# A change to a kernel

A Trainium2 kernel in raw Bass. Each change is traced through the code before it is run; then its result is given, and at the end why.

## The inputs

From the reference program:

~~~python
D_MODEL = 1024
BATCH = 1
SEQ = 512
DEPTH = 2
CHUNK = 64
MEM_LEN = 256
N_MIXERS = 2
N_A = (DEPTH + 1) // 2
N_B = DEPTH // 2
D_LRU = D_MODEL // 2
LRU_BLOCKS = 8
LRU_BLK = D_LRU // LRU_BLOCKS
CONV_WIDTH = 4
LRU_C = 8.0
FOX_HEADS = 8
FOX_HD = 64
FOX_WIDTH = FOX_HEADS * FOX_HD
Q_BLOCK = 128
XA_HEADS = 4
XA_HD = 128
XA_WIDTH = XA_HEADS * XA_HD
D_FF = 4 * D_MODEL
EPS = 1e-6
NEG_INF = -1e30
D_RWKV = D_MODEL // 2
HEAD_SIZE = 64
N_HEADS = D_RWKV // HEAD_SIZE
D_DECAY_LORA = max(32, int(round(1.8 * D_MODEL ** 0.5 / 32)) * 32)
D_AAA_LORA = max(32, int(round(1.8 * D_MODEL ** 0.5 / 32)) * 32)
D_MV_LORA = max(32, int(round(0.7 * D_MODEL ** 0.5 / 32)) * 32)
D_GATE_LORA = max(32, int(round(0.6 * D_MODEL ** 0.8 / 32)) * 32)
D_POOL = D_MODEL // 2
POOL_WINDOWS = (2, 4, 8, 16)
N_POOL_GROUPS = len(POOL_WINDOWS)
POOL_GROUP = D_POOL // N_POOL_GROUPS
D_FF_2 = ((8 * D_MODEL // 3 + 255) // 256) * 256
N_IN = N_SHIFT + D_POOL + 2 * D_MODEL
def setup_inputs(seed=0):
    out = dict(first_inputs(seed))
    for name, value in second_inputs(seed + 1).items():
        if name != "x":
            out[name + "_2"] = value
    return out
def setup_inputs(seed=0):
    import zlib
    import numpy as np
    out = dict(_drawn_inputs(seed))
    spreads = {}
    factors = {'norm_mem': 8.0,
     'xa_q_gain': 8.0,
     'xa_k_gain': 8.0,
     'b_rgate': 8.0,
     'b_igate': 8.0,
     'fox_q_gain': 8.0,
     'fox_k_gain': 8.0,
     'norm1_g_2': 3.423,
     'v_down_2': 5.148,
     'mu_v_2': 8.0,
     'w_up_2': 8.0,
     'a0_2': 8.0,
     'a_up_2': 3.713,
     'v0_2': 41.435,
     'v_up_2': 5.525,
     'k_k_2': 35.336,
     'k_a_2': 5.481,
     'r_k_2': 2.855,
     'lnx_g_2': 7.761,
     'lnx_b_2': 64.0,
     'pool_scale_2': 5.754,
     'norm2_g_2': 7.276}
    for name, (base, spread) in spreads.items():
        noise = np.random.default_rng([zlib.crc32(name.encode()), seed]).standard_normal(out[name].shape)
        drawn = base * np.exp(spread * noise) if base else spread * noise
        out[name] = __import__('jax').numpy.asarray(drawn.astype(out[name].dtype))
    for name, factor in factors.items():
        out[name] = (out[name] * factor).astype(out[name].dtype)
    return out
~~~

## The kernel

This version passes the check below. Parts that the changes do not touch are left out, as marked.

~~~python
from contextlib import ExitStack
import concourse.bass as bass
from concourse import mybir
F32 = mybir.dt.float32
F32R = mybir.dt.float32r
ALU = mybir.AluOpType
ACT = mybir.ActivationFunctionType
AX = mybir.AxisListType
P = 128
D = 1024
T = 512
KT = D // P
NT = T // P
MEM = 256
# ... lines 15 to 17 left out
FOX_H = 8
# ... lines 19 to 21 left out
SLAB = 256
# ... lines 23 to 29 left out
ADA_COLS = 192
N_MOD = 6 * D
# ... lines 32 to 56 left out
class Plan:
    def __init__(self):
        self.job = {}
        self.slab = {}
# ... lines 61 to 63 left out
    def add(self, *key):
        assert key not in self.job, key
        self.job[key] = self.n
        self.n += 1
    def slab_jobs(self, name, layer, s, blocks):
        self.slab[name, layer, s] = len(self.last)
# ... lines 70 to 72 left out
    def lin(self, name, layer, slabs, blocks=2):
        for s in range(slabs):
            self.slab_jobs(name, layer, s, blocks)
    def mixed(self, name, layer, slabs, blocks, other, other_layer, first):
        for s in range(slabs):
            self.slab_jobs(name, layer, s, blocks)
            if s == 0:
                for i in range(4):
                    self.add(other, other_layer, first + i)
# ... lines 82 to 89 left out
    def walk(self):
# ... lines 91 to 96 left out
        for l in range(2):
            self.add("ms", 2 * l)
# ... lines 99 to 119 stand in the diff
            self.add("ms", 2 * l + 1)
# ... lines 121 to 129 stand in the diff
                self.lin("vl", l, 1, 1)
            self.slab_jobs("r2", l, 0, 2)
# ... lines 132 to 197 left out
    def mark(self, ins):
        self.n += 1
        ins.then_inc(self.sem, 1)
# ... lines 201 to 203 left out
    def settle(self):
        self.eng.wait_ge(self.sem, self.n)
def program(nc, d, out):
    plan = Plan()
    J = plan.job
    VEC = vector_rows()
    ctx = ExitStack()
    with ctx:
# ... lines 212 to 221 left out
        vec = sb("vec", [P, 3 * P])
# ... lines 223 to 225 left out
        mean_128 = sb("mean_128", [P, P])
        mean_64 = sb("mean_64", [P, P])
        sum_64 = sb("sum_64", [P, P])
        ones = sb("ones", [P, 8])
# ... lines 230 to 239 left out
        mod = sb("mod", [P, 2, 48])
        gmod = sb("gmod", [P, 4, 8])
# ... lines 242 to 244 left out
        gq8 = sb("gq8", [P, 2])
# ... lines 246 to 251 left out
        ho = sb("ho", [P, 2 * KT * T])
        e = ExitStack()
        mh = sb("mh", [P, KT, T], F32R, e)
        ml = sb("ml", [P, KT, T], F32R, e)
        e.close()
        mo = sb("mo", [P, 2 * KT * T])
        REST = 16 * 1024
        rest = sb("rest", [P, REST])
        def carve(buf, off, *shape):
            n = 1
            for x in shape:
                n *= x
            assert off + n <= buf.shape[1], (off, shape)
            v = buf[:, off:off + n]
            names = "abcd"[:len(shape)]
            if len(shape) == 1:
                return v
            return v.rearrange(f"p ({' '.join(names)}) -> p {' '.join(names)}",
                               **{k: s for k, s in zip(names, shape)})
        B = 4 * T
# ... lines 272 to 285 left out
        ada_acc = carve(rest, B + 9 * T + 2 * KT * ADA_COLS, N_MOD)
        mK = [carve(rest, B, 4, MEM), carve(rest, 0, 4, MEM)]
        mV = [carve(rest, B + 2 * T, MT_, T), carve(rest, 2 * T, MT_, T)]
        XQ = carve(rest, B + 4 * T, 4, T)
        o = B + 8 * T
        U = carve(rest, o, 4, T + 3)
        G = carve(rest, o + B + 12, 4, T)
        UC = carve(rest, o + 2 * B + 12, 4, T)
        WR = carve(rest, o + 3 * B + 12, 4, P)
        WI = carve(rest, o + 3 * B + 12 + T, 4, P)
        RB = carve(ho, 0, 4, T)
        IB = carve(ho, B, 4, T)
        DB = carve(ho, 2 * B, 4, T)
# ... lines 299 to 311 stand in the diff
        GL = carve(rest, o, 2, T)
        ST = carve(rest, o + 2 * T, 3, 4, HD)
# ... lines 314 to 333 left out
        mixed = [K2[:, t, :] for t in range(4)] + [A2[:, t, :] for t in range(4)]
# ... lines 335 to 337 left out
        def S(name):
            if name not in made:
                made[name] = ctx.enter_context(nc.semaphore(name))
            return made[name]
# ... lines 342 to 347 left out
        s_aug = S("decay_rows_landed")
# ... lines 349 to 357 left out
        ada_done = S("ada_done")
        block = ctx.enter_context(nc.Block())
        def V(name, i=0, rows=P):
            c = VEC[name][0] + i
            return vec[0:rows, c:c + 1]
        def bank(job):
            return psum[:, job % BANKS, :]
        def half(x):
            return x[:, None, :]
        def ready(eng, job, more=0):
            eng.wait_ge(written, job + 1 + more)
        def evacuated(eng, job, more=0):
            eng.wait_ge(bank_read[job % BANKS], job // BANKS + 1 + more)
# ... lines 371 to 384 left out
        def _(sp):
            sp.dma_start(x_tok, d["x"][0].rearrange("(t p) f -> p t f", p=P)).then_inc(s_x, 16)
            sp.dma_start(mem_tok, d["mem"][0].rearrange("(t p) f -> p t f", p=P)).then_inc(s_mem, 16)
            def cols(w):
                return w.rearrange("(k p) n -> p k n", p=P)
            def slab(g, src, K=KT, n=SLAB, more=0):
                if g >= 2:
                    sp.wait_ge(raw_used, g - 1 + more)
                sp.dma_start(raw[:, g % 2, 0:K, 0:n], src).then_inc(landed[g % 2], 16)
            def lin(name, layer, w, col, slabs=2):
                for s in range(slabs):
                    slab(plan.slab[name, layer, s], cols(w)[:, :, col + s * SLAB:col + (s + 1) * SLAB])
            for l in range(2):
# ... lines 398 to 412 stand in the diff
                    for i in range(4):
                        slab(g0 + i, cols(d["w_mlp_in"][l])[:, :, bass.ds(c * D + i * SLAB, SLAB)], more=8 * c)
# ... lines 415 to 453 left out
            sp.wait_ge(s_out, 16 * NT)
        @block.gpsimd
        def _(pool):
# ... lines 457 to 504 left out
            pool.sem_inc(hid_done, 2)
            pool.sem_inc(ada_done, 16)
            per = N_MOD // ADA_COLS // CHUNKS1
            for l in range(2):
                if l:
# ... lines 510 to 515 stand in the diff
                for c in loop(pool, CHUNKS1):
                    for s in range(per):
                        pool.wait_ge(ada_done, 8 * (n0 + s) + 8 + c * (8 * per))
# ... lines 519 to 531 left out
        def _(act):
            q = Seq(act, S("act_seq"))
            def hi(g, c=0, slabs=0, last=None, jobs=0):
                if g >= len(plan.last):
                    return
                act.wait_ge(landed[g % 2], 16 * (g // 2 + 1) + 8 * slabs * c)
                if g >= 2:
                    act.wait_ge(written, (plan.last[g - 2] if last is None else last) + 1 + jobs * c)
                act.activation(whi[:, g % 2, :, :], raw[:, g % 2, :, :], ACT.Copy).then_inc(hi_done, 1)
            def free(ins, job):
                ins.then_inc(bank_read[job % BANKS], 1)
            def evac(name, layer, dest, slabs=range(2), n=T, func=ACT.Copy):
                for s in slabs:
                    hi(plan.slab[name, layer, s] + 1)
                    for b in range(2):
                        j = J[name, layer, s, b]
                        ready(act, j)
                        free(act.activation(dest(2 * s + b), bank(j)[:, 0:n], func), j)
            def evac_tokens(name, layer, dest, tiles, slabs=range(2)):
                for s in slabs:
                    hi(plan.slab[name, layer, s] + 1)
                    for b in range(tiles):
                        j = J[name, layer, s, b]
                        ready(act, j)
                        free(act.activation(dest[:, b, s * SLAB:(s + 1) * SLAB], bank(j)[:, 0:SLAB], ACT.Copy), j)
# ... lines 557 to 571 left out
            def squares(sq, tiles):
                for i, x in enumerate(tiles):
                    act.activation(sq[:, i, :], x, ACT.Square).then_inc(S("head_sq"), 1)
            def roots(rs, l, first, n=T):
                for i in range(4):
                    j = J["hn", l, first + i]
# ... lines 578 to 584 stand in the diff
                            ready(act, J[name + "_t", l, i - 2])
                        for s, (dst, src, scale) in enumerate(parts(i)):
# ... lines 587 to 590 left out
                    if 1 <= i <= units:
                        j = J[name + "_t", l, i - 1]
                        ready(act, j)
                        if i >= 3:
# ... lines 595 to 604 stand in the diff
                act.dma_start(vrows[c % P:c % P + n, c // P, :], src).then_inc(s_vec, 16)
# ... lines 606 to 637 left out
            act.activation(cact[:, :], vec[:, VEC["c_2"][0]:VEC["c_2"][0] + 8], ACT.Silu).then_inc(S("c_act"), 1)
# ... lines 639 to 652 left out
            for l in range(2):
                norm_squares(2 * l)
                if l == 0:
                    for i in range(4):
                        evacuated(act, J["memT", i])
                    for m in range(2):
                        for t in range(KT):
                            act.activation(mh[:, t, m * MEM:(m + 1) * MEM], memT[:, t, :], ACT.Copy,
                                           scale=V("norm_mem", 8 * m + t)).then_inc(S("mem_hi"), 1)
                norm_root(2 * l)
                norm_hi(2 * l)
                if l == 0:
# ... lines 665 to 667 left out
                    squares(m_sq, [mK[0][:, t, :] for t in range(4)])
                    evac_tokens("memv", 0, mV[0], MT_, [0])
# ... lines 670 to 729 stand in the diff
                    def fox_o(i, p):
                        h, t = i // NT, i % NT
# ... lines 732 to 734 left out
                def xa_parts(i):
                    b = bank(J["xa_s", l, i])
                    return [(a_p[:, i % 2, s * MEM:(s + 1) * MEM], b[:, s * MEM:(s + 1) * MEM], float(P) ** -0.5)
# ... lines 738 to 743 stand in the diff
                norm_root(2 * l + 1)
                norm_hi(2 * l + 1)
                g0, j0, n0 = plan.slab["up", (l, 0), 0], J["up", (l, 0), 0, 0], 32 * l
                for c in loop(act, CHUNKS1):
                    for i in range(8):
                        hi(g0 + i + 1, c, 8, j0 + 2 * i - 1, 16)
                        for b in range(2) if i < 4 else ():
# ... lines 751 to 755 left out
                            act.activation(mh[:, m, :], f_t[:, m % 2, :], ACT.Square).then_inc(hid_hi, 1)
            for l in range(2):
# ... lines 758 to 870 left out
                def gated(i, g0, j0, n0, c):
# ... lines 872 to 878 left out
                    for b in range(2):
                        m, j = 2 * i + b, j0 + 4 * i + 2 + b
                        evacuated(act, j, 3 * c)
                        act.activation(mh[:, m, :], f_v[:, m % 2, :], ACT.Copy).then_inc(hid_hi, 1)
# ... lines 883 to 900 left out
        def _(dve):
            q = Seq(dve, S("dve_seq"))
            def free(ins, job):
                ins.then_inc(bank_read[job % BANKS], 1)
            def f32(x):
                return x.bitcast(F32)
            def lo(g, more=0):
                if g >= len(plan.last):
                    return
                dve.wait_ge(hi_done, g + 1 + more)
                dve.tensor_tensor(wlo[:, g % 2, :, :], raw[:, g % 2, :, :], f32(whi[:, g % 2, :, :]), ALU.subtract)\
                   .then_inc(raw_used, 1)
            def lows(name, layer, slabs):
                for s in slabs if type(slabs) is list else range(slabs):
                    lo(plan.slab[name, layer, s] + 1)
            def norm(ni, gain, shift=None, between=None):
# ... lines 917 to 928 left out
                for t in range(KT + 1):
                    if t < KT:
                        if 3 <= t and ni < 8:
                            dve.wait_ge(S("norm_lo"), 8 * ni + t - 2)
                        if ni < 8:
                            dst = n_val[:, t % 3, :]
                        else:
                            dst = o_val[:, t, :]
                        dve.scalar_tensor_tensor(dst, xT[:, t, :], gain(t), n_rstd, ALU.mult, ALU.mult)\
                           .then_inc(S("norm_val"), 1)
                    if t >= 1 and ni < 8:
                        s = t - 1
                        dve.wait_ge(S("norm_hi"), 8 * ni + s + 1)
                        if shift:
                            b = mod[:, shift[0], shift[1] + s:shift[1] + s + 1]
                            dve.scalar_tensor_tensor(hl[:, s, :], n_val[:, s % 3, :], b, f32(hh[:, s, :]),
                                                     ALU.add, ALU.subtract).then_inc(S("norm_lo"), 1)
# ... lines 946 to 948 left out
            def head_norm(rs, l, first, i, parts, n=T):
                evacuated(dve, J["hn", l, first + i])
                q.mark(dve.reciprocal(rs[:, i, 0:n], rs[:, i, 0:n]))
                q.settle()
                for out, x, gain, r in parts:
                    ins = dve.scalar_tensor_tensor(out, x, gain, rs[r, i, 0:n], ALU.mult, ALU.mult)
                ins.then_inc(S("head_done"), 1)
            every = slice(0, P)
            def softplus_tail(x, e, s, u, p, dst, scale):
# ... lines 958 to 972 left out
                q.settle()
# ... lines 974 to 981 stand in the diff
                        c = 2 * (i % 2)
                        ready(dve, j)
                        src = bank(j)[:, 0:parts * n].rearrange("p (a n) -> p a n", a=parts)
# ... lines 985 to 990 left out
                    if 1 <= i <= units:
# ... lines 992 to 996 left out
                        for s in range(parts):
# ... lines 998 to 1007 stand in the diff
                    free(dve.tensor_tensor(xT[:, t, :], xT[:, t, :], bank(j), ALU.add), j)
# ... lines 1009 to 1023 left out
            dve.tensor_tensor(tiny[:, 2, 0:4], tiny[:, 4, 0:4], vec[:, c:c + 4], ALU.max).then_inc(S("lam_abs"), 1)
# ... lines 1025 to 1033 left out
            for l in range(2):
                def mem_lo():
                    for m in range(2):
                        for t in range(KT):
                            ms = slice(m * MEM, (m + 1) * MEM)
                            dve.wait_ge(S("mem_hi"), 8 * m + t + 1)
                            dve.scalar_tensor_tensor(ml[:, t, ms], memT[:, t, :], V("norm_mem", 8 * m + t),
                                                     f32(mh[:, t, ms]), ALU.mult, ALU.subtract).then_inc(S("mem_lo"), 1)
                def x_tiles(t):
                    return [(XQ[:, t, :], XQ[:, t, :], V("xa_q_gain", l), every)]
# ... lines 1044 to 1060 stand in the diff
                            q.mark(dve.tensor_scalar(UC[:, t, :], U[:, t, 0:T], V("conv_w", t), V("conv_b", t), ALU.mult, ALU.add))
                        for j in range(1, 4):
                            q.settle()
                            for t in ts:
                                ins = dve.scalar_tensor_tensor(UC[:, t, :], U[:, t, j:j + T], V("conv_w", 4 * j + t),
                                                               UC[:, t, :], ALU.mult, ALU.add)
                                if j < 3:
# ... lines 1068 to 1099 stand in the diff
                        dve.memset(x[HD:HD + 2, :, :], 1.0).then_inc(S("decay_rows_one"), 1)
# ... lines 1101 to 1136 stand in the diff
                        at = (slice(a, a + HD), h // 2, slice(t * P, (t + 1) * P))
                        return ml[at], mh[at], p[a:a + HD, 0:P]
                    attention("fox", l, 4 * FOX_H, 8, lambda i: (1, P * (i % NT + 1)), 1.0, None, fox_o)
                def xa_o(i, p):
# ... lines 1141 to 1146 stand in the diff
                        j = J["wo", l, s, b]
# ... lines 1148 to 1153 left out
                for c in loop(dve, CHUNKS1):
                    for i in range(8):
# ... lines 1156 to 1158 left out
                        for k in range(KT):
# ... lines 1160 to 1162 left out
                            else:
                                dve.wait_ge(ada_done, a0 + 8 * i + k + 64 * c)
                                ins = dve.scalar_tensor_tensor(acc, w, cact[:, k:k + 1], acc, ALU.mult, ALU.add)
                            ins.then_inc(ada_done, 1)
                        for b in range(2):
                            m, j = 2 * i + b, j0 + 2 * i + b
                            if i < 4:
# ... lines 1170 to 1175 left out
                                dve.tensor_tensor(ml[:, m, :], f_v[:, m % 2, :], f32(mh[:, m, :]), ALU.subtract)\
                                   .then_inc(hid_done, 1)
# ... lines 1178 to 1195 stand in the diff
                    shifted[0] += 1
                    dve.wait_ge(S("shift_own"), SHIFT_TILES * l + shifted[0])
# ... lines 1198 to 1219 left out
                dve.tensor_tensor(SG, C2, SG, ALU.subtract).then_inc(S("cum_decay"), 1)
                before_tiles(1, "k2", 1, K2)
                evacuated(dve, J["k2", l, 1, 1])
                for t in range(4):
                    dve.tensor_scalar(KK[:, t, :], K2[:, t, :], V("k_k_2", 4 * l + t), None, ALU.mult).then_inc(S("kk_raw"), 1)
# ... lines 1225 to 1236 left out
                dve.sem_inc(S("kk_done"), 1)
# ... lines 1238 to 1387 left out
                        dve.tensor_tensor(mixed[2 * p + b], BON[:, b, :], BON[:, 2 + b, :], ALU.add).then_inc(S("mixed"), 1)
# ... lines 1389 to 1398 left out
                def gated(i, g0, j0, n0, c):
# ... lines 1400 to 1407 left out
                    for b in range(2):
                        m = 2 * i + b
                        dve.wait_ge(hid_hi, n0 + m + 1 + 8 * c)
                        dve.tensor_tensor(ml[:, m, :], f_v[:, m % 2, :], f32(mh[:, m, :]), ALU.subtract).then_inc(hid_done, 1)
# ... lines 1412 to 1436 left out
        def _(pe):
            todo = [0]
            def start(*key, c=0, jobs=0):
                j = J[key]
                assert j == todo[0], (key, j, todo)
                todo[0] += 1
                if j >= BANKS:
                    pe.wait_ge(bank_read[j % BANKS], j // BANKS + (jobs // BANKS) * c)
                return bank(j)
            def done(ins):
                ins.then_inc(written, 1)
# ... lines 1448 to 1451 left out
            def linear(name, layer, s, operand, K=KT, blocks=2, n=T, before=None, c=0, slabs=0, jobs=0):
                g = plan.slab[name, layer, s]
                pe.wait_ge(raw_used, g + 1 + slabs * c)
                xh, xl = operand
                for b in range(blocks):
                    p = start(name, layer, s, b, c=c, jobs=jobs)
                    for k in range(K):
                        if before and b == 0:
                            before(k)
                        w = (slice(0, P), g % 2, k, slice(b * P, (b + 1) * P))
                        ins = three(p[:, 0:n], whi[w], wlo[w], xh[:, k, 0:n], xl[:, k, 0:n], k == 0, k == K - 1)
                    done(ins)
            def linear_tokens(name, layer, s, operand, tiles):
# ... lines 1465 to 1480 left out
            def normed(ni):
                return lambda k: pe.wait_ge(S("norm_lo"), 8 * ni + k + 1)
            def head_means(l, first, m, sq, n=T):
                for i in range(4):
# ... lines 1485 to 1490 stand in the diff
                        done(scores(i, start(name + "_s", l, i)))
                    if 1 <= i <= units:
                        pe.wait_ge(S("att_probs"), base + i)
# ... lines 1494 to 1510 left out
            for i in range(4):
# ... lines 1512 to 1515 left out
                        ins = pe.transpose(p[:, a:a + P], mem_tok[:, s, (2 * i + t) * P:(2 * i + t + 1) * P], ident[:, :])
                done(ins)
# ... lines 1518 to 1523 stand in the diff
                    for s in range(2):
                        linear("memk", 0, s, mem_operand[0], n=MEM)
# ... lines 1526 to 1559 stand in the diff
                        n = P * (t + 1)
                        a = HD + 2
                        pe.matmul(p[:, 0:n], qaug[0:a, hd, t * P:(t + 1) * P], kaug[0:a, hd, 0:n], start=True, stop=False)
# ... lines 1563 to 1575 left out
                pe.wait_ge(S("head_done"), 8 if l == 0 else 24)
# ... lines 1577 to 1594 left out
                def mixer_out(k):
                    if k >= 4:
                        evacuated(pe, J["xa_o", l, 2 * (k - 4) + 1])
                    elif l == 0:
                        pe.wait_ge(S("lru_lo"), 1)
# ... lines 1600 to 1605 left out
                for c in loop(pe, CHUNKS1):
                    for s in range(4):
                        linear("up", (l, 0), s, h, before=normed(2 * l + 1) if s == 0 else None, c=c, slabs=8, jobs=16)
                    for s in range(4):
# ... lines 1610 to 1622 stand in the diff
                    linear("vl", l, 0, h, blocks=1)
# ... lines 1624 to 1652 left out
                for m in range(NT):
# ... lines 1654 to 1679 left out
                    pe.wait_ge(S("inv_start"), 4 * (NT * l + m) + 4)
# ... lines 1681 to 1840 left out
~~~

## The check

Each version is built for the chip and then run in the instruction-level simulator with its race detector on. The run must end, and the outputs must be finite and agree with the reference within bounds. A version can fail by a data race, a semaphore race, a deadlock, NaN or inf, wrong values, a read of memory that it has not written, or a refusal by the build. The simulator fills memory that was never written with NaN and refuses most reads of bytes that still belong to an earlier tile. The race detector takes semaphore waits and drains, with what follows from them, as order. Queue order serves between TensorE's matmuls and transposes, except in the row-tile case below; on another engine it does not order a compute instruction's write after an earlier compute instruction's read, whatever the distance. It also counts as data races, when nothing orders them, two engines on one PSUM bank and 32-partition quadrant, reads included; two matmuls from different row tiles of one tiling mode into one bank and quadrant; and two Pool instructions in which different Q7 cores both read or both write the same 16 partitions, the cores being counted from each operand's start partition. A wait on an engine's compute instruction covers its earlier compute instructions. Most reads of SBUF or PSUM bytes last written under another tensor's name are refused, padding included.

## Change 1, to the kernel above

~~~diff
--- before.py
+++ after.py
@@ -99,21 +99,21 @@
             if l == 0:
                 self.lin("memk", 0, 2)
                 self.mixed("memv", 0, 2, 2, "hn", 0, 0)
-                for name in ("u", "gate", "xq"):
-                    self.lin(name, l, 2)
+                self.lin("u", 0, 2)
+                self.lin("xq", 0, 2)
+                self.mixed("gate", 0, 2, 2, "hn", 0, 4)
                 for t in range(4):
                     self.add("rgate", t)
                     self.add("igate", t)
-                self.mixed("memk", 1, 2, 2, "hn", 0, 4)
+                self.lin("memk", 1, 2)
                 self.lin("memv", 1, 2)
             else:
-                self.mixed("q", l, 2, 2, "hn", 1, 0)
-                self.mixed("k", l, 2, 2, "hn", 1, 4)
-                self.mixed("v", l, 2, 4, "hn", 1, 8)
+                self.add("mod", 0)
                 self.lin("f", l, 1, 1)
-                self.lin("xq", l, 2)
-                for i in range(4):
-                    self.add("hn", l, 12 + i)
+                self.mixed("xq", l, 2, 2, "hn", 1, 0)
+                self.mixed("q", l, 2, 2, "hn", 1, 4)
+                self.mixed("k", l, 2, 2, "hn", 1, 8)
+                self.mixed("v", l, 2, 4, "hn", 1, 12)
                 self.attend("fox", l, 4 * FOX_H)
             self.attend("xa", l, 2 * XA_H)
             self.lin("wo", l, 4)
@@ -121,9 +121,10 @@
             for c in range(CHUNKS1):
                 self.lin("up", (l, c), 4)
                 self.lin("down", (l, c), 4)
-            self.add("mod", l)
         for l in range(2):
             self.add("ms", 4 + 2 * l)
+            if l == 0:
+                self.add("mod", 1)
             self.lin("lat", l, 1)
             self.lin("gl1", l, 1, 1)
             if l:
@@ -299,13 +300,13 @@
         vtok = carve(rest, o, NT, T)
         qaug = carve(rest, o + B, FOX_H, T)
         kaug = carve(rest, o + B + FOX_H * T, FOX_H, T)
-        fbuf = carve(ho, 3 * B, 4, T)
+        fbuf = carve(rest, o, 4, T)
+        fwork = carve(rest, B + 4 * T, 2, T)
         a_p = carve(ho, 2 * B, 2, T)
         a_t = carve(ho, 2 * B + 2 * T, 2, T)
         m_sq = carve(rest, o + 3 * B + 12 + 2 * T, 4, MEM)
         m_rs = carve(rest, o + 3 * B + 12 + 4 * T, 4, MEM)
-        x_sq = carve(ho, 3 * B, 4, T)
-        x_rs = carve(rest, o + 3 * B + 12 + 2 * T, 4, T)
+        x_sq = carve(rest, o + 3 * B + 12 + 2 * T, 4, T)
         h_sq, h_rs, qraw, kraw = (carve(mo, i * B, 4, T) for i in range(4))
         R2, K2, A2, KK, BON = (carve(rest, (1 + i) * B, 4, T) for i in range(5))
         o = 6 * B
@@ -398,15 +399,15 @@
                 if l == 0:
                     lin("memk", 0, d["w_mem_kv"][0], 0)
                     lin("memv", 0, d["w_mem_kv"][0], T)
-                    for i, name in enumerate(("u", "gate", "xq")):
+                    for i, name in ((0, "u"), (2, "xq"), (1, "gate")):
                         lin(name, l, d["w_in_a"][0], i * T)
                     lin("memk", 1, d["w_mem_kv"][1], 0)
                     lin("memv", 1, d["w_mem_kv"][1], T)
                 else:
+                    slab(plan.slab["f", l, 0], cols(d["w_in_b"][0])[:, :, 3 * T:3 * T + P], n=P)
+                    lin("xq", l, d["w_in_b"][0], 3 * T + FOX_H)
                     for i, name in enumerate(("q", "k", "v")):
                         lin(name, l, d["w_in_b"][0], i * T)
-                    slab(plan.slab["f", l, 0], cols(d["w_in_b"][0])[:, :, 3 * T:3 * T + P], n=P)
-                    lin("xq", l, d["w_in_b"][0], 3 * T + FOX_H)
                 lin("wo", l, d["w_out"][l], 0, 4)
                 g0 = plan.slab["up", (l, 0), 0]
                 for c in loop(sp, CHUNKS1):
@@ -510,6 +511,13 @@
                     pool.wait_ge(S("decay_rows"), 2)
                     pool.dma_start(qaug[HD:HD + 1, :, :], fbuf[0:FOX_H, 0, :]).then_inc(s_aug, 16)
                     pool.dma_start(kaug[HD + 1:HD + 2, :, :], fbuf[0:FOX_H, 1, :]).then_inc(s_aug, 16)
+                else:
+                    pool.wait_ge(S("lru_a"), 1)
+                    pool.tensor_tensor(DB, RB, RB, ALU.mult).then_inc(S("lru_a2"), 1)
+                    evacuated(pool, J["igate", 3])
+                    pool.tensor_tensor(IB, IB, UC, ALU.mult).then_inc(S("lru_iu"), 1)
+                    pool.wait_ge(S("lru_scan"), 4)
+                    pool.tensor_tensor(UC, UC, G, ALU.mult).then_inc(S("lru_y"), 1)
                 ready(pool, J["ms", 2 * l + 1])
                 w = d["ada_w_2"][l].rearrange("(k p) n -> p k n", p=P)
                 n0 = l * CHUNKS1 * per
@@ -578,7 +586,7 @@
                     ready(act, j)
                     free(act.activation(rs[:, i, :], bank(j)[:, 0:n], ACT.Sqrt, bias=epst[:, 0:1]), j)
             def attention(name, l, units, base, parts, cols, o):
-                for i in range(units + 2):
+                for i in range(units + 3):
                     if i < units:
                         act.wait_ge(S("att_max"), base + i + 1)
                         if i >= 2:
@@ -595,10 +603,10 @@
                             ready(act, J[name + "_o", l, i - 3])
                         n = cols(i - 1)
                         free(act.activation(a_t[:, (i - 1) % 2, 0:n], bank(j)[:, 0:n], ACT.Copy), j)
-                    if i >= 2:
-                        j = J[name + "_o", l, i - 2]
+                    if i >= 3:
+                        j = J[name + "_o", l, i - 3]
                         ready(act, j)
-                        dst, src = o(i - 2, bank(j))
+                        dst, src = o(i - 3, bank(j))
                         act.activation(dst, src, ACT.Copy).then_inc(S("att_hi"), 1)
             def rows(name, src):
                 c, n = VEC[name]
@@ -670,60 +678,66 @@
                     roots(m_rs, 0, 0, MEM)
                     evac_tokens("memv", 0, mV[0], MT_, [1])
                     evac("u", l, lambda t: U[:, t, 3:T + 3])
-                    evac("gate", l, lambda t: G[:, t, :], func=ACT.Gelu_apprx_tanh)
                     evac("xq", l, lambda t: XQ[:, t, :])
+                    for i in range(4):
+                        evacuated(act, J["xq", l, i // 2, i % 2])
+                    act.wait_ge(S("head_done"), 4)
+                    squares(x_sq, [XQ[:, t, :] for t in range(4)])
+                    evac("gate", l, lambda t: G[:, t, :], [0], func=ACT.Gelu_apprx_tanh)
+                    hi(plan.slab["gate", l, 1] + 1)
+                    roots(x_sq, 0, 4)
+                    for b in range(2):
+                        j = J["gate", l, 1, b]
+                        ready(act, j)
+                        free(act.activation(G[:, 2 + b, :], bank(j), ACT.Gelu_apprx_tanh), j)
                     for t in range(4):
                         for dst, name, b in ((RB, "rgate", "b_rgate"), (IB, "igate", "b_igate")):
                             j = J[name, t]
                             ready(act, j)
                             free(act.activation(dst[:, t, :], bank(j), ACT.Sigmoid, bias=V(b, t)), j)
-                    for i in range(4):
-                        evacuated(act, J["xq", l, i // 2, i % 2])
-                    squares(x_sq, [XQ[:, t, :] for t in range(4)])
                     act.wait_ge(S("lru_loga"), 4)
                     act.activation(U[:, :, 0:T], RB, ACT.Tanh, scale=-1.0).then_inc(S("lru_tanh"), 1)
                     act.wait_ge(S("lru_tanh"), 1)
                     act.activation(RB, RB, ACT.Exp).then_inc(S("lru_a"), 1)
                     evac("memk", 1, lambda t: mK[1][:, t, :], [0], MEM)
-                    roots(x_rs, 0, 4)
                     act.wait_ge(S("lru_1ma2"), 1)
                     act.activation(U[:, :, 0:T], U[:, :, 0:T], ACT.Sqrt).then_inc(S("lru_root"), 1)
                     evac("memk", 1, lambda t: mK[1][:, t, :], [1], MEM)
                     evac_tokens("memv", 1, mV[1], MT_)
-                    act.wait_ge(S("lru_y"), 1)
-                    act.activation(mh[:, 0:4, :], UC, ACT.Copy).then_inc(S("lru_hi"), 1)
                 else:
                     for i in range(4):
                         evacuated(act, J["memk", 1, i // 2, i % 2])
                     squares(h_sq[:, :, 0:MEM], [mK[1][:, t, :] for t in range(4)])
-                    evac("q", l, lambda t: qraw[:, t, :], [0])
-                    roots(h_rs[:, :, 0:MEM], l, 0, MEM)
-                    evac("q", l, lambda t: qraw[:, t, :], [1])
-                    for i in range(4):
-                        evacuated(act, J["q", l, i // 2, i % 2])
-                    squares(h_sq, [qraw[:, t, :] for t in range(4)])
-                    evac("k", l, lambda t: kraw[:, t, :], [0])
-                    act.wait_ge(S("head_done"), 8 + 4)
-                    roots(h_rs, l, 4)
-                    evac("k", l, lambda t: kraw[:, t, :], [1])
-                    for i in range(4):
-                        evacuated(act, J["k", l, i // 2, i % 2])
-                    squares(h_sq, [kraw[:, t, :] for t in range(4)])
-                    evac_tokens("v", l, vtok, NT, [0])
-                    act.wait_ge(S("head_done"), 8 + 8)
-                    roots(h_rs, l, 8)
-                    evac_tokens("v", l, vtok, NT, [1])
                     hi(plan.slab["f", l, 0] + 1)
-                    evac("xq", l, lambda t: XQ[:, t, :])
-                    for i in range(4):
-                        evacuated(act, J["xq", l, i // 2, i % 2])
-                    squares(h_sq, [XQ[:, t, :] for t in range(4)])
-                    act.wait_ge(S("head_done"), 8 + 12)
-                    roots(h_rs, l, 12)
                     act.wait_ge(S("forget_x"), 1)
                     q.mark(act.activation(fbuf[0:FOX_H, 1, :], fbuf[0:FOX_H, 0, :], ACT.Abs))
                     q.settle()
                     act.activation(fbuf[0:FOX_H, 1, :], fbuf[0:FOX_H, 1, :], ACT.Exp, scale=-1.0).then_inc(S("forget_exp"), 1)
+                    dst = {"q": lambda t: qraw[:, t, :], "k": lambda t: kraw[:, t, :], "xq": lambda t: XQ[:, t, :]}
+                    first, n = 0, MEM
+                    act.wait_ge(S("forget_end"), 1)
+                    for name in ("xq", "q", "k", "v"):
+                        if name == "v":
+                            act.wait_ge(s_aug, 32)
+                            evac_tokens("v", l, vtok, NT, [0])
+                        else:
+                            evac(name, l, dst[name], [0])
+                        if first:
+                            act.wait_ge(S("head_done"), 8 + first)
+                        hi(plan.slab[name, l, 1] + 1)
+                        roots(h_rs[:, :, 0:n], l, first, n)
+                        first, n = first + 4, T
+                        for b in range(4 if name == "v" else 2):
+                            j = J[name, l, 1, b]
+                            ready(act, j)
+                            if name == "v":
+                                free(act.activation(vtok[:, b, SLAB:2 * SLAB], bank(j)[:, 0:SLAB], ACT.Copy), j)
+                            else:
+                                free(act.activation(dst[name](2 + b), bank(j), ACT.Copy), j)
+                        if name != "v":
+                            for i in range(4):
+                                evacuated(act, J[name, l, i // 2, i % 2])
+                            squares(h_sq, [dst[name](t) for t in range(4)])
                     def fox_parts(i):
                         n = P * (i % NT + 1)
                         return [(a_p[:, i % 2, 0:n], bank(J["fox_s", 1, i])[:, 0:n], 1.0)]
@@ -738,6 +752,9 @@
                             for s in range(2)]
                 attention("xa", l, 2 * XA_H, 40 * l, xa_parts, lambda i: T,
                           lambda i, p: (mh[:, 4 + i // 2, (i % 2) * MEM:(i % 2 + 1) * MEM], p[:, 0:MEM]))
+                if l == 0:
+                    act.wait_ge(S("lru_y"), 1)
+                    act.activation(mh[:, 0:4, :], UC, ACT.Copy).then_inc(S("lru_hi"), 1)
                 for s in range(4):
                     hi(plan.slab["wo", l, s] + 1)
                 norm_squares(2 * l + 1)
@@ -974,8 +991,19 @@
                 ins = dve.scalar_tensor_tensor(dst, p, 2.0 * scale, u, ALU.mult, ALU.add)
                 q.mark(ins)
                 q.settle()
+            def adaln(l):
+                j = J["mod", l]
+                ready(dve, j)
+                c = VEC["ada_b_2"][0] + 48 * l
+                free(dve.tensor_tensor(mod[:, l, :], bank(j)[:, 0:48], vec[:, c:c + 48], ALU.add), j)
+                evacuated(dve, j)
+                for i, name in enumerate(("norm1_g_2", "norm2_g_2")):
+                    c = VEC[name][0] + 8 * l
+                    q.mark(dve.scalar_tensor_tensor(gmod[:, 2 * l + i, :], mod[:, l, 8 + 24 * i:16 + 24 * i], 1.0,
+                                                    vec[:, c:c + 8], ALU.add, ALU.mult))
+                q.settle()
             def attention(name, l, units, base, width, scale, probs, o):
-                for i in range(units + 2):
+                for i in range(units + 3):
                     if i < units:
                         j = J[name + "_s", l, i]
                         parts, n = width(i)
@@ -998,10 +1026,10 @@
                             x = a_p[:, (i - 1) % 2, s * n:(s + 1) * n]
                             ins = dve.tensor_scalar(x, x, stat[:, 2, c + s:c + s + 1], None, ALU.mult)
                         ins.then_inc(S("att_probs"), 1)
-                    if i >= 2:
-                        j = J[name + "_o", l, i - 2]
-                        dve.wait_ge(S("att_hi"), base + i - 1)
-                        low, high, src = o(i - 2, bank(j))
+                    if i >= 3:
+                        j = J[name + "_o", l, i - 3]
+                        dve.wait_ge(S("att_hi"), base + i - 2)
+                        low, high, src = o(i - 3, bank(j))
                         free(dve.tensor_tensor(low, src, f32(high), ALU.subtract), j)
             def add_x(j, t, gate=None):
                 if gate is None:
@@ -1044,17 +1072,19 @@
                 def mem_tiles(t):
                     return [(mK[l][:, t, :], mK[l][:, t, :], V("xa_k_gain", l), every)]
                 norm(2 * l, lambda t: V("norm_mix", 8 * l + t), between=mem_lo if l == 0 else None)
+                if l == 1:
+                    adaln(0)
                 if l == 0:
                     lows("memk", 0, 2)
-                    lows("memv", 0, 1)
-                    for t in range(4):
-                        head_norm(m_rs, 0, 0, t, mem_tiles(t), MEM)
-                    lows("memv", 0, [1])
+                    lows("memv", 0, 2)
                     q.mark(dve.memset(U[:, :, 0:3], 0.0))
-                    lows("u", l, 2)
+                    for s in range(2):
+                        lows("u", l, [s])
+                        for t in (2 * s, 2 * s + 1):
+                            head_norm(m_rs, 0, 0, t, mem_tiles(t), MEM)
                     q.settle()
                     for s in range(2):
-                        lows("gate", l, [s])
+                        lows("xq", l, [s])
                         ts = (2 * s, 2 * s + 1)
                         for t in ts:
                             evacuated(dve, J["u", l, t // 2, t % 2])
@@ -1068,32 +1098,27 @@
                                     q.mark(ins)
                                 else:
                                     ins.then_inc(S("conv"), 1)
-                    lows("xq", l, 2)
+                    lows("gate", l, 2)
+                    for t in range(2):
+                        head_norm(x_sq, 0, 4, t, x_tiles(t))
                     for t in range(4):
                         evacuated(dve, J["rgate", t])
                         dve.tensor_scalar(RB[:, t, :], RB[:, t, :], nsp[:, t:t + 1], None, ALU.mult).then_inc(S("lru_loga"), 1)
                     lows("memk", 1, [0])
-                    dve.wait_ge(S("lru_a"), 1)
-                    q.mark(dve.tensor_tensor(DB, RB, RB, ALU.mult))
-                    q.settle()
+                    dve.wait_ge(S("lru_a2"), 1)
                     dve.scalar_tensor_tensor(U[:, :, 0:T], DB, 1.0, U[:, :, 0:T], ALU.add, ALU.mult).then_inc(S("lru_1ma2"), 1)
-                    evacuated(dve, J["igate", 3])
-                    q.mark(dve.tensor_tensor(IB, IB, UC, ALU.mult))
                     lows("memk", 1, [1])
-                    for t in range(4):
-                        head_norm(x_rs, 0, 4, t, x_tiles(t))
+                    head_norm(x_sq, 0, 4, 2, x_tiles(2))
                     lows("memv", 1, [0])
-                    q.settle()
+                    head_norm(x_sq, 0, 4, 3, x_tiles(3))
                     dve.wait_ge(S("lru_root"), 1)
+                    dve.wait_ge(S("lru_iu"), 1)
                     q.mark(dve.tensor_tensor(IB, IB, U[:, :, 0:T], ALU.mult))
                     lows("memv", 1, [1])
                     q.settle()
                     for t in range(4):
-                        q.mark(dve.tensor_tensor_scan(UC[:, t, :], RB[:, t, :], IB[:, t, :], 0.0, ALU.mult, ALU.add))
-                    q.settle()
-                    dve.tensor_tensor(UC, UC, G, ALU.mult).then_inc(S("lru_y"), 1)
-                    dve.wait_ge(S("lru_hi"), 1)
-                    dve.tensor_tensor(ml[:, 0:4, :], UC, f32(mh[:, 0:4, :]), ALU.subtract).then_inc(S("lru_lo"), 1)
+                        dve.tensor_tensor_scan(UC[:, t, :], RB[:, t, :], IB[:, t, :], 0.0, ALU.mult, ALU.add)\
+                           .then_inc(S("lru_scan"), 1)
                 else:
                     ready(dve, J["mod", 0])
                     for x in (qaug, kaug):
@@ -1101,36 +1126,30 @@
                     def pair(raw_, out, gain, t):
                         return [(out[0:HD, 2 * t + i, :], raw_[HD * i:HD * i + HD, t, :], gain[HD * i:HD * i + HD, :],
                                  slice(HD * i, HD * i + HD)) for i in range(2)]
-                    lows("q", l, [0])
-                    for t in range(4):
-                        head_norm(h_rs, l, 0, t, mem_tiles(t), MEM)
-                    lows("q", l, [1])
-                    lows("k", l, [0])
-                    for t in range(4):
-                        head_norm(h_rs, l, 4, t, pair(qraw, qaug, gq8[:, 0:1], t))
-                    lows("k", l, [1])
-                    lows("v", l, [0])
-                    for t in range(4):
-                        head_norm(h_rs, l, 8, t, pair(kraw, kaug, V("fox_k_gain"), t))
-                    lows("v", l, [1])
                     lows("f", l, 1)
-                    lows("xq", l, 1)
                     j = J["f", l, 0, 0]
                     ready(dve, j)
-                    ready(dve, J["xq", l, 1, 1])
-                    lo(plan.slab["xq", l, 1] + 1)
                     dve.tensor_scalar(fbuf[0:FOX_H, 0, :], bank(j)[0:FOX_H, :], V("b_forget", 0, FOX_H), -1.0,
                                       ALU.add, ALU.mult).then_inc(S("forget_x"), 1)
                     dve.wait_ge(S("forget_x"), 1)
                     free(dve.memset(fbuf[0:FOX_H, 3, :], 1.0), j)
                     dve.wait_ge(S("forget_exp"), 1)
                     f = [fbuf[0:FOX_H, i, :] for i in range(4)]
-                    softplus_tail(f[0], f[1], f[2], a_p[0:FOX_H, 0, :], a_p[0:FOX_H, 1, :], f[1], 1.0)
+                    softplus_tail(f[0], f[1], f[2], fwork[0:FOX_H, 0, :], fwork[0:FOX_H, 1, :], f[1], 1.0)
                     dve.tensor_tensor_scan(f[0], f[3], f[1], 0.0, ALU.mult, ALU.subtract).then_inc(S("decay_rows"), 1)
                     dve.wait_ge(S("decay_rows"), 1)
                     dve.tensor_scalar(f[1], f[0], -1.0, None, ALU.mult).then_inc(S("decay_rows"), 1)
-                    for t in range(4):
-                        head_norm(h_rs, l, 12, t, x_tiles(t))
+                    dve.sem_inc(S("forget_end"), 1)
+                    lows("xq", l, [0])
+                    groups = [mem_tiles, x_tiles, lambda t: pair(qraw, qaug, gq8[:, 0:1], t),
+                              lambda t: pair(kraw, kaug, V("fox_k_gain"), t)]
+                    steps = [("xq", 1), ("q", 0), ("q", 1), ("k", 0), ("k", 1), ("v", 0), ("v", 1)]
+                    for i, (name, s) in enumerate(steps):
+                        lows(name, l, [s])
+                        g = i // 2
+                        ts = (0, 1) if i % 2 == 0 else (2, 3)
+                        for t in ts if i < 6 else range(4):
+                            head_norm(h_rs, l, 4 * g, t, groups[g](t), T if g else MEM)
                     def fox_o(i, p):
                         h, t = i // NT, i % NT
                         a = HD * (h % 2)
@@ -1141,6 +1160,9 @@
                     at = (slice(0, P), 4 + i // 2, slice((i % 2) * MEM, (i % 2 + 1) * MEM))
                     return ml[at], mh[at], p[:, 0:MEM]
                 attention("xa", l, 2 * XA_H, 40 * l, lambda i: (2, MEM), float(P) ** -0.5, None, xa_o)
+                if l == 0:
+                    dve.wait_ge(S("lru_hi"), 1)
+                    dve.tensor_tensor(ml[:, 0:4, :], UC, f32(mh[:, 0:4, :]), ALU.subtract).then_inc(S("lru_lo"), 1)
                 for s in range(4):
                     lo(plan.slab["wo", l, s] + 1)
                     for b in range(2):
@@ -1178,18 +1200,10 @@
                             else:
                                 ready(dve, j, 16 * c)
                                 add_x(j, m - 8)
-                j = J["mod", l]
-                ready(dve, j)
-                c = VEC["ada_b_2"][0] + 48 * l
-                free(dve.tensor_tensor(mod[:, l, :], bank(j)[:, 0:48], vec[:, c:c + 48], ALU.add), j)
-                evacuated(dve, j)
-                for i, name in enumerate(("norm1_g_2", "norm2_g_2")):
-                    c = VEC[name][0] + 8 * l
-                    q.mark(dve.scalar_tensor_tensor(gmod[:, 2 * l + i, :], mod[:, l, 8 + 24 * i:16 + 24 * i], 1.0,
-                                                    vec[:, c:c + 8], ALU.add, ALU.mult))
-            q.settle()
             for l in range(2):
                 norm(4 + 2 * l, lambda t: gmod[:, 2 * l, t:t + 1], (l, 0))
+                if l == 0:
+                    adaln(1)
                 shifted = [0]
                 def before_part(name, s, b, mu, dst, rows=P):
                     j = J[name, l, s, b]
@@ -1485,6 +1499,12 @@
                     pe.wait_ge(S("head_sq"), (8 if l else 0) + first + i + 1)
                     p = start("hn", l, first + i)
                     done(pe.matmul(p[:, 0:n], m[:, :], sq[:, i, 0:n], start=True, stop=True))
+            def adaln(l):
+                p = start("mod", l)
+                pe.wait_ge(ada_done, 256 * (l + 1) + 16)
+                for n in range(48):
+                    ins = pe.matmul(p[:, n:n + 1], ada_acc[:, n * P:(n + 1) * P], ones[:, 0:1], start=True, stop=True)
+                done(ins)
             def attention(name, l, units, base, scores, turn, values):
                 for i in range(units + 2):
                     if i < units:
@@ -1518,6 +1538,8 @@
             h, y = (hh, hl), (mh, ml)
             for l in range(2):
                 mean_square(2 * l)
+                if l == 1:
+                    adaln(0)
                 mem_operand = [(mh[:, :, m * MEM:(m + 1) * MEM], ml[:, :, m * MEM:(m + 1) * MEM]) for m in range(2)]
                 if l == 0:
                     pe.wait_ge(S("mem_lo"), 16)
@@ -1526,34 +1548,33 @@
                     linear_tokens("memv", 0, 0, mem_operand[0], MT_)
                     head_means(0, 0, mean_128, m_sq, MEM)
                     linear_tokens("memv", 0, 1, mem_operand[0], MT_)
-                    for name in ("u", "gate", "xq"):
+                    for name in ("u", "xq"):
                         for s in range(2):
                             linear(name, l, s, h, before=normed(0) if name == "u" and s == 0 else None)
+                    linear("gate", l, 0, h)
+                    head_means(0, 4, mean_128, x_sq)
+                    linear("gate", l, 1, h)
                     pe.wait_ge(S("conv"), 4)
                     pe.wait_ge(s_small, 256)
                     for t in range(4):
                         for name, w in (("rgate", WR), ("igate", WI)):
                             p = start(name, t)
                             done(pe.matmul(p, w[:, t, :], UC[:, t, :], start=True, stop=True))
-                    linear("memk", 1, 0, mem_operand[1], n=MEM)
-                    head_means(0, 4, mean_128, x_sq)
-                    linear("memk", 1, 1, mem_operand[1], n=MEM)
+                    for s in range(2):
+                        linear("memk", 1, s, mem_operand[1], n=MEM)
                     for s in range(2):
                         linear_tokens("memv", 1, s, mem_operand[1], MT_)
                 else:
-                    linear("q", l, 0, h, before=normed(2))
-                    head_means(l, 0, mean_128, h_sq, MEM)
-                    linear("q", l, 1, h)
-                    linear("k", l, 0, h)
-                    head_means(l, 4, mean_64, h_sq)
-                    linear("k", l, 1, h)
-                    linear_tokens("v", l, 0, h, NT)
-                    head_means(l, 8, mean_64, h_sq)
-                    linear_tokens("v", l, 1, h, NT)
-                    linear("f", l, 0, h, blocks=1)
-                    for s in range(2):
-                        linear("xq", l, s, h)
-                    head_means(l, 12, mean_128, h_sq)
+                    linear("f", l, 0, h, before=normed(2), blocks=1)
+                    means = [mean_128, mean_128, mean_64, mean_64]
+                    for g, name in enumerate(("xq", "q", "k", "v")):
+                        for s in range(2):
+                            if name == "v":
+                                linear_tokens("v", l, s, h, NT)
+                            else:
+                                linear(name, l, s, h)
+                            if s == 0:
+                                head_means(l, 4 * g, means[g], h_sq, T if g else MEM)
                     pe.wait_ge(s_aug, 32)
                     def fox_scores(i, p):
                         hd, t = i // NT, i % NT
@@ -1610,13 +1631,10 @@
                         linear("down", (l, 0), s, y, c=c, slabs=8, jobs=16,
                                before=(lambda k: pe.wait_ge(hid_done, n0 + k + 3 + 8 * c)) if s == 0 else None)
                 todo[0] += 16 * (CHUNKS1 - 1)
-                p = start("mod", l)
-                pe.wait_ge(ada_done, 256 * (l + 1) + 16)
-                for n in range(48):
-                    ins = pe.matmul(p[:, n:n + 1], ada_acc[:, n * P:(n + 1) * P], ones[:, 0:1], start=True, stop=True)
-                done(ins)
             for l in range(2):
                 mean_square(4 + 2 * l)
+                if l == 0:
+                    adaln(1)
                 linear("lat", l, 0, h, before=normed(4 + 2 * l))
                 linear("gl1", l, 0, h, blocks=1)
                 if l:
~~~

### Trace

1. Hunks in order.
- Plan: layer 0 order is u, xq, gate (mixed with hn 4..7), gates, memk 1, memv 1. Layer 1 is mod 0, f, xq, q, k, v, each of the last four mixed with four hn jobs. mod 1 goes after ms 4.
- Buffers: fbuf, new fwork, x_sq move inside `rest`; x_rs goes.
- SP: slab order.
- Pool: three tensor_tensor ops with lru_a2, lru_iu, lru_y.
- ACT and DVE attention: output handled at `i - 3`, `units + 3` trips.
- ACT, DVE and PE layer bodies: reordered; forget_end and lru_scan are new; `adaln` becomes a helper. The lru_hi and lru_lo split moves after the xa attention.

2. Addresses in `rest`, in floats: B=2048, o=6144. XQ 4096..6144, U 6144..8204, G 8204..10252, UC 10252..12300, WR/WI 12300..13324, m_sq 13324..14348, m_rs 14348..15372. New x_sq is 13324..15372, exactly m_sq plus m_rs. fbuf is 6144..8192, the same as vtok. fwork is 4096..5120, inside XQ. qaug is 8192..12288, kaug 12288..16384, ada_acc 9728..15872. All fit in 16384.

3. Does x_sq overwrite live m_rs? ACT runs `act.wait_ge(S("head_done"), 4)` before `squares(x_sq, ...)`. The count is 4 only after all four mem head_norms, which read m_rs; the hn matmuls that read m_sq came earlier. `roots(x_sq, 0, 4)` is in place: each root waits for its hn job, the only reader of that tile. Closed.

4. Job and slab order, layer 0. The plan and PE agree: u0 u1 xq0 xq1 gate0 hn4..7 gate1, gates, memk 1, memv 1. SP uses `(0, "u"), (2, "xq"), (1, "gate")`, so xq keeps column 2T and gate T. ACT hi order: u1, xq0, xq1, gate0, gate1, memk1_0. DVE lo order: memv 0 gives memv1 and u0, then u1, xq0, xq1, gate0, gate1, memk1_0. Could head_norm 2,3 wait on ACT while ACT waits on head_done 4? DVE first needs hi(xq0), which is issued in `evac("u")` before that wait. No cycle.

5. The h buffers. RB, IB and DB lie in `ho`. The names and sizes suggest hh and hl share it, though lines 246 to 251 are left out. RB is written after rgate, which PE issues after gate 1, the last reader of h. Pool writes DB after lru_a, later still. x_sq is now written before gate 1 and is outside `ho`, as it has to be.

6. Pool chain. DB=RB*RB waits lru_a, which follows Exp. DVE waits lru_a2, then reads DB and the tanh in U; tanh precedes lru_a through lru_tanh, so it is ordered. Pool waits for igate 3 and multiplies IB by UC; conv reached PE through `conv` and then igate. DVE waits both lru_root and lru_iu before writing IB, so the scan cannot overwrite UC while Pool reads it. Four scans raise lru_scan to 4. Pool then reads G, which ACT wrote before Sqrt and lru_root. Pool touches SBUF only, in fp32, from partition 0, so each core keeps its own 16 partitions; the Trainium skill's GPSIMD page warns only of partitions written by a different core.

7. Is DB reused too soon by a_p? The DVE read of DB raises lru_1ma2, and ACT waits for that before any xa probability write. Closed. The mh and ml tiles 0..3 are written after attention; every memk 1 and memv 1 matmul that read them has been evacuated by then. The PE wait on lru_lo stays in `mixer_out`. ml reads UC after lru_hi, hence after lru_y. Closed.

8. Can the Pool DMA of ada weights hit G or U? It is issued after `ready(pool, J["ms", 2 * l + 1])`, and ms 1 follows wo, which follows lru_lo and lru_y. The ada_acc writes on DVE follow wo jobs too. Ordered.

9. Attention. PE still issues s_i, t_(i-1), o_(i-2). With three jobs per middle trip and eight banks (the mod 0 shift changes no period), o_(i-2) blocks t_(i+2) of PE trip i+3. ACT and DVE free it on their trip i+1, needing PE jobs only up to that trip. For i=3, DVE waits att_hi base+1, which is output 0. For the last trip, units+2, output units-1 waits base+units. Totals 8, 40, 48 match the bases 0, 8, 40. No deadlock.

10. mod 0. PE: mean_square(2), adaln(0), f, as planned. DVE: norm(2), adaln(0). PE's wait 256+16 on ada_done covers the DVE reads of the weight stage, so DVE writing fbuf over that stage after ready(mod 0) is ordered. The qaug/kaug memsets also follow mod 0, so PE has finished ada_acc.

11. Forget gate. f reads h after norm_lo. DVE writes fbuf[0], ACT writes fbuf[1] after forget_x, and the softplus uses fwork. ACT evacuates XQ over fwork only after forget_end. That increment is a sequencer one; does it cover the fwork reads? It follows `dve.wait_ge(S("decay_rows"), 1)`, met when the scan completed, after softplus settled. The later f[1] op does not touch fwork. vtok over fbuf waits `s_aug, 32`, both DMAs landed. Closed.

12. Layer 1 groups. ACT at q: evac q[0] does hi(q1), then head_done 12. DVE reaches 12 at step 1 after lo(q1). At k: hi(k1), then 16; DVE step 2 needs hi(k0), issued after 12, and step 3 hi(k1). At v: hi(v1), then 20; DVE steps 4 and 5 need hi(v0) and hi(v1). Step 6 needs hi(wo0), issued before roots of group 3. Total 8+16=24, PE's wait. h_sq is rewritten only after `roots` waited for the matmuls; h_rs only after the head_done wait. Means: 128, 128, 64, 64 for mem, xq, q, k. Correct.

13. mod 1. PE: ms 4, mod 1, lat; the plan agrees. norm(4) uses gmod from adaln(0), settled. DVE's adaln(1) comes before KK (8192..10240) is written, and GL's producers lat and gl1 follow mod 1 on PE. Who initialises ST, inside ada_acc, is in lines left out, so that point rests on no printed line.

14. Chunk loops: lengths 8 and 16 and their bases come from the plan. hi at i=7 of layer 0 now prepares f, whose 128 columns land with the usual 16; the stale columns are not used by `blocks=1`. Sound.

15. No printed line gives a fault. The riskiest new access is the XQ evacuation over fwork, closed by `act.wait_ge(S("forget_end"), 1)`; next is x_sq over m_rs, closed by the head_done wait. What remains is early writers of the ada_acc area in the left-out lines. The forecast is a pass.

Verdict before the run: it passes the check (chance of passing: 83 in 100).

### Result

The version failed with a data race.

~~~text
RaceCondition: Single-core race (core 0)
WRITE(rest) without proper synchronization with prior op READ(rest) which is PE instruction #3103, but this WRITE is only synchronized with PE instructions through #3003.
Prior Instruction I-10177 :  PE Matmult wait:S[bank_read4]>=24 out=[dt.float32@psum_set+2048:[[4096, 128], [1, 128]]] in=[dt.float32@rest_set+12288:[[16384, 66], [1, 128]], dt.float32@rest_set+8192:[[16384, 66], [1, 128]]] start_tensor_calc=True stop_tensor_calc=False tile_size=(128, 128) tile_position=(0, 0) 
Current Instruction I-4561 : DVE TensorScalarPtr wait:S[dve_seq]>=91 out=[dt.float32@rest_set+12288:[[16384, 64], [1, 512]]] in=[dt.float32@mo_set+6144:[[8192, 64], [1, 512]], dt.float32@vec_set+85:[[384, 64], [1, 1]], dt.float32@mo_set+2048:[[8192, 64], [1, 512]]] op0=AluOpType.mult reverse0=False op1=AluOpType.mult reverse1=False apply_transpose=False is_tensor_scalar_addr=False is_scalar_tensor_tensor=True is_tensor_tensor_scan=False negate_second_output=False 
~~~

## Trying a fix

The prior read, PE #3103, is the first `fox_scores` matmul: 66 rows of `kaug` (`rest` 12288) and `qaug` (8192). The current write, I-4561, is DVE's `head_norm` of `kraw` (`mo` 6144) into `kaug` head 0, with PE known only through #3003. PE thus read first. Before these scores the only printed wait is `pe.wait_ge(s_aug, 32)`. Previously both decay rows came after the q and k norms on DVE, so it covered them. The change moved f first and lost that; the `head_done` 24 wait stands only after fox attention. The repair can hold PE until layer 0's 8 plus four groups of 4 norms, 24, are done. Waiting beside `s_aug` covers `qaug` too and keeps the early forget work.

~~~diff
--- before.py
+++ after.py
@@ -1577,4 +1577,5 @@
                                 head_means(l, 4 * g, means[g], h_sq, T if g else MEM)
                     pe.wait_ge(s_aug, 32)
+                    pe.wait_ge(S("head_done"), 24)
                     def fox_scores(i, p):
                         hd, t = i // NT, i % NT
~~~

The last k norm raises `head_done` to 24, and that wait covers DVE's earlier q and k writes. No cycle arises: PE has issued v slab 1 and hn 12 to 15, while DVE's last step needs only `hi` of wo slab 0 and the roots, both before ACT waits on fox jobs. `vtok` is ordered through ACT and `att_probs`. The remaining risk is a later hidden fault, such as left-out early writers over `ada_acc` before mod 1. Chance of passing: 84 in 100.

The patched version passed the check.

The run confirms that the added wait lets the whole check pass; the patched version was not run on a chip. It cures the fault. It gives up overlap of the first scores with later k norms: a wait for 21 + `hd // 2` inside `fox_scores` would also do by the code, untried. One phrase of the cause is false, "the only printed wait": `start` also has `pe.wait_ge(bank_read[j % BANKS]`, though it leaves the k norms uncovered.

## Why change 1 failed

The rule comes from the code and the message: PE may read `qaug` and `kaug` only behind waits that cover the DVE norms that write them. Before the change, DVE program order put those norms ahead of `decay_rows`, and the Pool DMA carried that order on to `s_aug`.

In the failing version the q norms are still covered, by another path. The first fox score takes the bank of `hn` 12, eight jobs earlier. ACT frees that bank in `roots`, after waiting for `head_done` 8 + 12. That is 20, so the q norms are done. The k norms are counts 21 to 24, and nothing before the scores waits for them.

A chip could be harmed too. The Trainium skill's overview says that engines run in parallel and synchronize only through semaphores, so scores could use whatever an earlier use of `rest` left in those rows instead of the normalised keys. This was not run.

The trace in hindsight. Step 12 left the gap, though its counts hold. It said "Total 8+16=24, PE's wait", but that line, `pe.wait_ge(S("head_done"), 8 if l == 0 else 24)`, stands after the fox scores and guards the later xa attention. Only the count was checked, not which reads come before it.

Step 11 followed `s_aug` as the release of `fbuf` for `vtok` and never asked what else PE drew from it. No step visited the reads in `pe.matmul(p[:, 0:n], qaug[0:a, hd, t * P:(t + 1) * P], kaug[0:a, hd, 0:n], start=True, stop=False)`.

The diff showed the loss. The removed DVE block has both `pair` norms before `forget_x`. The new one has `decay_rows` before the `steps` loop, with the k norms under `range(4)` at `i` equal to 6. Step 15 was therefore false in saying that no printed line gives a fault.

To carry over. When a producer block moves earlier on its engine, list every write that used to precede its semaphore increment, and check that each consumer of that semaphore still has a wait covering those of the writes whose bytes it touches. A matching final count elsewhere guards only the accesses issued after it.
